# A change to a kernel

A Trainium2 kernel in Tile. Each change is traced through the code before it is run; then its result is given, and at the end why.

## The inputs

From the reference program:

~~~python
D_MODEL = 1024
BATCH = 1
SEQ = 512
DEPTH = 2
D_FF = 2816
FFN_HALF = 0.5
DN_HEAD_DIM = 128
DN_HEADS = D_MODEL // 128
DN_WIDTH = DN_HEADS * DN_HEAD_DIM
DN_CONV = 4
DN_CHUNK = 64
SB_HEAD_DIM = 128
SB_HEADS = D_MODEL // 128
SB_WIDTH = SB_HEADS * SB_HEAD_DIM
SB_BLOCK = 128
IN_SIZES = (3 * DN_WIDTH, DN_WIDTH, DN_HEADS, DN_HEADS, SB_WIDTH, SB_WIDTH, SB_WIDTH, D_MODEL, D_MODEL)
N_IN = 4 * DN_WIDTH + 2 * DN_HEADS + 3 * SB_WIDTH + 2 * D_MODEL
RMS_EPS = 1e-6
L2_EPS = 1e-6
kernel_name = "hybrid_deltanet_stickbreaking_macaron"
_drawn_inputs = setup_inputs
def setup_inputs(seed: int = 0) -> dict:
    key = jax.random.key(seed)
    ks = jax.random.split(key, 20)
    L = DEPTH
    def dense(k, shape, fan_in):
        return jax.random.normal(k, shape, jnp.float32) * (fan_in ** -0.5)
    def gain(k, shape):
        return 1.0 + 0.1 * jax.random.normal(k, shape, jnp.float32)
    dt = jnp.exp(jax.random.uniform(ks[8], (L, DN_HEADS), jnp.float32, math.log(1e-3), math.log(1e-1)))
    return {
        "x": jax.random.normal(ks[0], (BATCH, SEQ, D_MODEL), jnp.float32),
        "ffn1_norm": gain(ks[1], (L, D_MODEL)),
        "ffn1_w_in": dense(ks[2], (L, D_MODEL, 2 * D_FF), D_MODEL),
        "ffn1_w_out": dense(ks[3], (L, D_FF, D_MODEL), D_FF),
        "mix_norm": gain(ks[4], (L, D_MODEL)),
        "w_in": dense(ks[5], (L, D_MODEL, N_IN), D_MODEL),
        "dn_conv_w": dense(ks[6], (L, DN_CONV, 3 * DN_WIDTH), DN_CONV),
        "dn_a_log": jnp.log(jax.random.uniform(ks[7], (L, DN_HEADS), jnp.float32, 1.0, 16.0)),
        "dn_dt_bias": dt + jnp.log(-jnp.expm1(-dt)),
        "dn_out_norm": gain(ks[9], (L, DN_HEAD_DIM)),
        "sb_q_norm": gain(ks[10], (L, SB_HEAD_DIM)),
        "sb_k_norm": gain(ks[11], (L, SB_HEAD_DIM)),
        "w_branch_a": dense(ks[12], (L, DN_WIDTH, D_MODEL), DN_WIDTH),
        "w_branch_b": dense(ks[13], (L, SB_WIDTH, D_MODEL), SB_WIDTH),
        "w_out": dense(ks[14], (L, D_MODEL, D_MODEL), D_MODEL),
        "ffn2_norm": gain(ks[15], (L, D_MODEL)),
        "ffn2_w_in": dense(ks[16], (L, D_MODEL, 2 * D_FF), D_MODEL),
        "ffn2_w_out": dense(ks[17], (L, D_FF, D_MODEL), D_FF),
    }
def setup_inputs(seed=0):
    import zlib
    import numpy as np
    out = dict(_drawn_inputs(seed))
    spreads = {}
    factors = {}
    for name, (base, spread) in spreads.items():
        noise = np.random.default_rng([zlib.crc32(name.encode()), seed]).standard_normal(out[name].shape)
        drawn = base * np.exp(spread * noise) if base else spread * noise
        out[name] = __import__('jax').numpy.asarray(drawn.astype(out[name].dtype))
    for name, factor in factors.items():
        out[name] = (out[name] * factor).astype(out[name].dtype)
    return out
~~~

## The kernel

This version passes the check below. Parts that the changes do not touch are left out, as marked.

~~~python
import heapq
from contextlib import ExitStack
import concourse.bass as bass
import concourse.tile as tile
from concourse import mybir
from concourse._compat import with_exitstack
F32 = mybir.dt.float32
F32R = mybir.dt.float32r
AF = mybir.ActivationFunctionType
ALU = mybir.AluOpType
AX = mybir.AxisListType
PSUM = bass.MemoryType.PSUM
P = 128
SEQ = 512
NTB = SEQ // P
D = 1024
KD = D // P
DFF = 2816
KF = DFF // P
DEPTH = 2
# ... lines 21 to 33 stand in the diff
    HOP = 250.0
    def __init__(self, nc):
        self.t = 0.0
# ... lines 37 to 64 left out
    def spawn(self, chain, delay=0.0):
        self.n += 1
        heapq.heappush(self.q, (max(self.t, self.cur) + delay, self.n, chain))
    def step(self):
        ready, n, chain = heapq.heappop(self.q)
        self.cur = self.t = max(self.t, ready)
        self.last = None
        extra = next(chain, None)
        if extra is not None:
            heapq.heappush(self.q, (max(self.t, self.cur) + extra, n, chain))
        self.cur = self.t
    def tick(self):
        while self.q and self.q[0][0] <= self.t:
            self.step()
        self.cur = self.t
        self.last = None
    def until(self, done):
        while not done():
            self.step()
    def both(self, *chains):
        q = [(self.t, c) for c in chains]
        while q:
# ... lines 87 to 93 left out
            if extra is not None:
                q.append((max(self.t, self.cur) + extra, c))
    def after(self, ticket, chain):
        before = self.tickets.get(ticket)
        mine = self.tickets[ticket] = []
        def run():
            while before is not None and not before:
                yield 500
            yield from chain
            mine.append(True)
        return run()
    def idle(self, engine, limit=800):
        end = self.t + limit
        while self.free[engine] > self.t + 100 and self.t < end:
# ... lines 108 to 110 left out
    def done(self, ticket):
        return self.tickets.get(ticket) in (None, [True])
class Engine:
    def __init__(self, weave, name, engine):
        self.weave, self.name, self.engine = weave, name, engine
    def __getattr__(self, op):
# ... lines 117 to 119 left out
        def run(*args, **kw):
            aps = [a for a in list(args) + list(kw.values()) if hasattr(a, "shape")]
            sizes = []
            for a in aps:
                n = 1
                for d in a.shape[1:]:
                    n *= d
                sizes.append(n)
            self.weave.charge(self.name, op, sizes, aps)
            return f(*args, **kw)
        return run
class Trunk:
    def __init__(self, ctx, tc, depth, w):
        self.tc = tc
        self.nc = self.weave = Weave(tc.nc)
        self.w = w
        e = ctx.enter_context
        self.cst = e(tc.tile_pool(name="cst", bufs=1))
        self.xop = e(tc.tile_pool(name="xop", bufs=1))
        self.wp = e(tc.tile_pool(name="wp", bufs=3))
        dram = e(tc.tile_pool(name="scr", bufs=1, space=bass.MemoryType.DRAM))
# ... lines 141 to 146 stand in the diff
        self.acc = e(tc.tile_pool(name="acc", bufs=3, space=PSUM))
        self.dps = e(tc.tile_pool(name="dps", bufs=3, space=PSUM))
        self.sps = e(tc.tile_pool(name="sps", bufs=2, space=PSUM))
# ... lines 150 to 157 stand in the diff
        t = self.cst.tile([P, P], F32, name=name)
        nc.gpsimd.memset(t, val)
        nc.gpsimd.affine_select(out=t, in_=t, compare_op=compare, fill=0.0, base=base,
                                pattern=[[step, P]], channel_multiplier=cm)
        return t
    def column(self, name, ap):
        nc = self.nc
        rows = ap.shape[0]
        dst = self.cst.tile([P, rows], F32, name="v_" + name)
        for r0 in range(0, rows, P):
            n = min(P, rows - r0)
            t = self.stat.tile([P, P], F32, tag="sq", bufs=3, name="vt")
# ... lines 170 to 172 left out
            nc.vector.tensor_copy(dst[:, r0:r0 + n], ps[:, :n])
        self.vcol[name] = dst
    def constants(self, first):
# ... lines 176 to 182 left out
        self.column(*first)
    def more_constants(self, vecs, a_log, dt_bias):
# ... lines 185 to 202 left out
        n = DEPTH * HEADS
# ... lines 204 to 215 left out
    def open_x(self):
        self.xguard = self.tc.tile_pool(name="xres", bufs=1, side=RIGHT, reuse_waits="tile")
        xres = self.xguard.__enter__()
        self.x = [xres.tile([P, SEQ], F32, name=f"x{k}") for k in range(KD)]
    def close_x(self):
        self.xguard.__exit__(None, None, None)
        self.x = None
    def load_x(self, x):
        nc = self.nc
        self.open_x()
        with self.tc.tile_pool(name="xin", bufs=1) as xin:
            half = D // 2
            toks = []
            for h in range(2):
                tt = xin.tile([P, NTB, half], F32, name=f"xin{h}")
                nc.sync.dma_start(
                    tt, x[:, h * half:(h + 1) * half].rearrange("(t p) d -> p t d", p=P))
                toks.append(tt)
                self.feed(h)
            for k in range(KD):
                ps = self.dps.tile([P, SEQ], F32, tag="dp", name="xps")
                h, c0 = divmod(k * P, half)
# ... lines 238 to 244 stand in the diff
        self.r = None
        self.xh = [None] * KD
        self.xl = [None] * KD
    def after_x(self, k):
# ... lines 249 to 255 left out
        nc.scalar.activation(xh, xk, AF.Copy, scale=g)
        nc.vector.scalar_tensor_tensor(xl, xk, g, xh.bitcast(F32), op0=ALU.mult, op1=ALU.subtract)
        self.xh[k], self.xl[k] = xh, xl
        if k == 0:
            self.ssq = sq = self.stat.tile([P, SEQ], F32, tag="junk", name="ssq")
        else:
            sq = self.stat.tile([P, SEQ], F32, tag="sq", bufs=3, name="sq")
# ... lines 263 to 265 left out
        if k == KD - 1:
            self.weave.spawn(self.finish_norm(), 2500)
    def finish_norm(self):
# ... lines 269 to 271 left out
        y = self.stat.tile([P, SEQ], F32, tag="r", name="r")
        tmp = self.stat.tile([P, SEQ], F32, tag="sq", bufs=3, name="rtmp")
        nc.scalar.activation(tmp, ps, AF.Ln, scale=1.0 / D, bias=self.eps[:, 0:1])
        nc.scalar.activation(y, tmp, AF.Exp, scale=-0.5)
        nc.vector.tensor_scalar(tmp, ps, 1.0 / D, EPS, op0=ALU.mult, op1=ALU.add)
        nc.vector.tensor_mul(tmp, tmp, y)
        nc.vector.tensor_mul(tmp, tmp, y)
        nc.vector.tensor_scalar(tmp, tmp, -0.5, 1.5, op0=ALU.mult, op1=ALU.add)
        nc.vector.tensor_mul(y, y, tmp)
        self.r = y
        yield 0
    def need_r(self):
        self.weave.until(lambda: self.r is not None)
    def weight_order(self, depth):
        w = self.w
        def ffn(w_in, w_out):
            for f in range(KF):
                yield w_in, 0, KD, f * P, P
                yield w_in, 0, KD, DFF + f * P, P
            for n in range(KD):
                for k0, nk in OUT_SPLIT:
                    yield w_out, k0, nk, n * P, P
        for l in range(depth):
            yield from ffn(w["ffn1_in"][l], w["ffn1_out"][l])
            yield w["in"][l], 0, KD, 4 * D, P
            n = 0
            for kind, pr in ORDER:
                if kind == "D":
                    for h in (2 * pr, 2 * pr + 1):
                        for s in (1, 0, 2, 3):
                            yield w["in"][l], 0, KD, s * D + h * P, P
                elif kind == "S":
# ... lines 304 to 316 stand in the diff
    def fetch(self):
        c = next(self.chunks, None)
        if c is None:
            return
        src, k0, nk, c0, n = c
        raw = self.wp.tile([P, 1024 // n, n], F32, tag="raw", bufs=2, name="raw")[:, :nk, :]
        self.nc.sync.dma_start(
            raw, src[k0 * P:(k0 + nk) * P, c0:c0 + n].rearrange("(k p) n -> p k n", p=P))
# ... lines 325 to 330 stand in the diff
        wl = self.wp.tile([P, 1024 // n, n], F32R, tag="wl", bufs=3, name="wl")[:, :nk, :]
        yield from self.weave.idle("scalar")
        nc.scalar.activation(wh, raw, AF.Copy)
        yield 0
        yield from self.weave.idle("vector")
        nc.vector.tensor_tensor(wl, raw, wh.bitcast(F32), op=ALU.subtract)
        self.parts.append((wh, wl))
    def feed(self, n):
        self.fetch()
        self.ahead()
    def next_weights(self):
        self.weave.until(lambda: self.parts)
        return self.parts.pop(0)
    def ahead(self):
        def run():
            if self.raws:
                yield from self.convert()
                self.fetch()
        self.weave.spawn(self.weave.after("weights", run()))
    def mm3(self, ps, w, x, start, stop):
# ... lines 351 to 354 left out
        self.weave.tick()
    def proj(self, xs=None, units=1):
        xh, xl = xs or (self.xh, self.xl)
        ws, pss = [], []
        for u in range(units):
            wh, wl = self.next_weights()
# ... lines 361 to 375 stand in the diff
        out = [self.acc.tile([P, 2, 256], F32, tag="acc", name="pt") for _ in range(2)]
        for k0 in (0, 4):
            wh, wl = self.next_weights()
            for a in range(2):
                for b in range(2):
                    ts = slice((2 * a + b) * P, (2 * a + b + 1) * P)
                    ps = out[a][:, b, :]
                    for k in range(4):
                        st = k0 + k == 0 and b == 0
                        sp = k0 + k == KD - 1
                        xh, xl = self.xh[k0 + k][:, ts], self.xl[k0 + k][:, ts]
                        nc.tensor.matmul(ps, xh, wh[:, k, :], start=st, stop=False, skip_group_check=True)
                        nc.tensor.matmul(ps, xl, wh[:, k, :], start=False, stop=False, skip_group_check=True)
                        nc.tensor.matmul(ps, xh, wl[:, k, :], start=False, stop=sp, skip_group_check=True)
# ... lines 390 to 395 stand in the diff
        hh, hl = [], []
        first = self.proj(units=2)
        self.need_r()
        r = self.r
        for f in range(KF):
            pg = self.proj() if f else first[0]
# ... lines 402 to 405 left out
            pu = self.proj() if f else first[1]
            nc.vector.tensor_mul(t, pu, t)
            h = hid.tile([P, SEQ], F32R, name=f"hh{f}")
            l = hid.tile([P, SEQ], F32R, name=f"hl{f}")
            nc.scalar.activation(h, t, AF.Copy)
            nc.vector.tensor_tensor(l, t, h.bitcast(F32), op=ALU.subtract)
            hh.append(h)
            hl.append(l)
        for n in range(KD):
            ps = self.acc.tile([P, SEQ], F32, tag="acc", name="po")
            for (k0, nk) in OUT_SPLIT:
                wh, wl = self.next_weights()
                for k in range(nk):
                    f = k0 + k
# ... lines 420 to 425 stand in the diff
    def small_rsqrt(self, y, v, t):
        nc = self.nc
        nc.scalar.activation(y, v, AF.Ln)
# ... lines 429 to 434 left out
    def token_scalars(self, l, pb):
        nc = self.nc
        m = self.mx
# ... lines 438 to 455 left out
        sh = [P, NTB, HEADS]
# ... lines 457 to 463 left out
        L8 = DEPTH * HEADS
        dtb = self.adt[:, L8 + l * HEADS:L8 + (l + 1) * HEADS].unsqueeze(1).to_broadcast(sh)
        nea = self.nea[:, l * HEADS:(l + 1) * HEADS].unsqueeze(1).to_broadcast(sh)
# ... lines 467 to 483 left out
        pg = self.dps.tile([P, 2, NTB * HEADS], F32, tag="dp", name="g_ps")
# ... lines 485 to 487 left out
        gg = m.tile([P, 2, NTB, HEADS], F32, name="gg")
        nc.vector.tensor_copy(gg.rearrange("p a b h -> p a (b h)"), pg)
        self.eg = m.tile([P, 2, NTB, HEADS], F32, name="eg")
# ... lines 491 to 494 left out
        nc.vector.tensor_sub(self.wl_, gg[:, 1], gg[:, 0])
        nc.scalar.activation(self.wl_, self.wl_, AF.Exp)
        self.scalars = True
# ... lines 498 to 504 stand in the diff
        nc.vector.tensor_mul(cb[:, 3:], ps, self.r)
        cw = [self.vcol["conv"][:, l * 96 + t * 24 + ch:l * 96 + t * 24 + ch + 1] for t in range(4)]
        def taps():
            nc.scalar.activation(out, cb[:, 0:SEQ], AF.Copy, scale=cw[0])
            for t in range(1, 4):
# ... lines 510 to 516 stand in the diff
        self.weave.until(lambda: self.weave.done(("dn", pr % 2)))
        qkv = self.mx.tile([P, 2, 4, SEQ], F32, tag="qkv", bufs=2, name="qkv")
        ready = list(ready)
        for hh in range(2):
            h = 2 * pr + hh
            for i, s in enumerate((1, 0, 2)):
# ... lines 523 to 533 stand in the diff
            nc.scalar.activation(qkv[:, hh], qkv[:, hh], AF.Silu)
        nc.scalar.preload_act_table_set("natural_log_exp_and_others")
        self.weave.free["scalar"] += 2600
# ... lines 537 to 544 stand in the diff
        yield from self.weave.both(*[self.dn_out(st, l) for st in pair])
    def col(self, t, h):
        return t[:, :, h]
    def bc(self, ap):
        return ap.unsqueeze(2).to_broadcast([P, NTB, P])
    def dn_stage1(self, st):
        nc = self.nc
        m = self.mx
        h, qk, vt = st["h"], st["qk"], st["vt"]
        hh = h % 2
        nt = self.stat.tile([P, NTB, P], F32, tag="sq", bufs=3, name="nt")
        nc.gpsimd.tensor_tensor(nt, self.m_le.unsqueeze(1).to_broadcast([P, NTB, P]),
# ... lines 557 to 563 stand in the diff
                nc.tensor.transpose(pk[:, b, :], qk[:, w, b * P:(b + 1) * P], self.ident)
            sq = self.stat.tile([P, SEQ], F32, tag="junk", name="ksq")
            for b in range(NTB):
                nc.scalar.activation(sq[:, b * P:(b + 1) * P], pk[:, b, :], AF.Square,
                                     accum_out=sc[:, 3, w * NTB + b:w * NTB + b + 1])
            if w == 0:
                nc.scalar.copy(kw, pk)
# ... lines 571 to 577 stand in the diff
        yield from self.small_rsqrt(y, nk, t)
        rki, gam, wg, rq = sc[:, 3, 0:4], sc[:, 4, 0:4], sc[:, 5, 0:4], sc[:, 6, 0:4]
        nc.vector.tensor_mul(rki, nk[:, 0:4], y[:, 0:4])
# ... lines 581 to 583 left out
        nc.vector.tensor_scalar(rq, y[:, 4:8], P ** -0.5, None, op0=ALU.mult)
# ... lines 585 to 588 left out
            nc.tensor.transpose(pv[:, b, :], vt[:, b * P:(b + 1) * P], self.ident)
        vr = vt.rearrange("p (b i) -> p b i", b=NTB)
        nc.vector.tensor_tensor(vr, pv, self.bc(rki), op=ALU.mult)
# ... lines 592 to 599 stand in the diff
                b = 2 * b2 + bb
                nc.tensor.matmul(pq[:, bb], qk[:, 0, b * P:(b + 1) * P], qk[:, :, b * P:(b + 1) * P],
                                 start=True, stop=True)
            es = e[:, 2 * b2:2 * b2 + 2, :]
            nc.vector.scalar_tensor_tensor(lt[:, 2 * b2:2 * b2 + 2, :], pq[:, :, 0, :], -1.0, es,
# ... lines 605 to 664 stand in the diff
            p1 = self.stat.tile(mk, F32, tag="sq", bufs=3, name="p1")
            nc.scalar.copy(p1, pp)
            yield 0
            if lev == 0:
                pn = self.dps.tile(mk, F32, tag="dp", name="pn")
                for b in range(NTB):
                    nc.tensor.matmul(pn[:, b, :], tt[:, b, :], p1[:, b, :], start=True, stop=True)
                for j in (0, 64):
                    nc.vector.tensor_copy(tn[j + 32:j + 64, :, j:j + 32], pn[j + 32:j + 64, :, j:j + 32])
                self.weave.cur = self.weave.t
            pt = self.dps.tile(mk, F32, tag="dp", name="pt_")
            for b in range(NTB):
                nc.tensor.matmul(pt[:, b, :], p1[:, b, :], tt[:, b, :], start=True, stop=True)
            if lev == 0:
                for j in (0, 64):
                    nc.scalar.copy(tt[j:j + 32, :, j + 32:j + 64], pt[j:j + 32, :, j + 32:j + 64])
            else:
                nc.scalar.copy(tt[0:64, :, 64:128], pt[0:64, :, 64:128])
            yield 0
    def dn_recur(self, st):
        nc = self.nc
        m = self.mx
        h = st["h"]
        for b in range(NTB):
            ts = slice(b * P, (b + 1) * P)
            first, last = b == 0, b == NTB - 1
            if not first:
# ... lines 692 to 695 left out
                nc.vector.scalar_tensor_tensor(rhs, pa[:, 0, :], self.neg[:, b, h:h + 1], st["vr"][:, b, :],
                                               op0=ALU.mult, op1=ALU.add)
                qs = m.tile([P, P], F32, tag=f"qs{h % 2}", bufs=1, name="qs")
                nc.scalar.activation(qs, pa[:, 1, :], AF.Copy, scale=self.eg[:, 0, b, h:h + 1])
                yield 0
            else:
                rhs = st["vr"][:, 0, :]
            py = self.dps.tile([P, P], F32, tag="dp", name="py")
            nc.tensor.matmul(py, st["tt"][:, b, :], rhs, start=True, stop=True)
            y = m.tile([P, P], F32, tag=f"y{h % 2}", bufs=1, name="y")
            nc.scalar.copy(y, py)
            yield 0
            po = self.dps.tile([P, 2, P], F32, tag="dp", name="po_")
            if not last:
                nc.tensor.matmul(po[:, 1, :], st["kw"][:, b, :], y, start=True, stop=True)
            nc.tensor.matmul(po[:, 0, :], st["at"][:, b, :], y, start=True, stop=True)
            if not last:
                s = m.tile([P, P], F32, tag=f"s{h % 2}", bufs=2, name="s")
                if first:
# ... lines 715 to 719 left out
            if first:
                nc.scalar.copy(st["vr"][:, b, :], po[:, 0, :])
            else:
                nc.vector.tensor_add(st["vr"][:, b, :], po[:, 0, :], qs)
            yield 0
    def dn_out(self, st, l):
        nc = self.nc
        m = self.mx
        h, o, sc, rq = st["h"], st["vr"], st["sc"], st["rq"]
        ss, y, t, v = sc[:, 0, 0:4], sc[:, 1, 0:4], sc[:, 2, 0:4], sc[:, 7, 0:4]
        sq = self.stat.tile([P, NTB, P], F32, tag="junk", name="osq")
        for b in range(NTB):
            nc.scalar.activation(sq[:, b, :], o[:, b, :], AF.Square, accum_out=sc[:, 0, b:b + 1])
        yield 0
        nc.vector.tensor_mul(v, ss, rq)
        nc.vector.tensor_mul(v, v, rq)
        nc.vector.tensor_scalar(v, v, 1.0 / P, EPS, op0=ALU.mult, op1=ALU.add)
        yield 0
        yield from self.small_rsqrt(y, v, t)
        nc.vector.tensor_mul(y, y, rq)
        yield 0
        for b in range(NTB):
            nc.scalar.activation(o[:, b, :], o[:, b, :], AF.Copy, scale=sc[:, 1, b:b + 1])
# ... lines 743 to 746 left out
        oa = self.stat.tile([P, SEQ], F32, tag="out", bufs=3, name="oa")
        nc.vector.scalar_tensor_tensor(oa, po, self.vcol["dno"][:, l:l + 1], st["z"], op0=ALU.mult, op1=ALU.mult)
        nc.sync.dma_start(self.osp[0, h], oa)
        yield 0
# ... lines 751 to 757 stand in the diff
        for w in range(2):
            pts = self.proj_tm()
            raw = m.tile([P, NTB, 256], F32, tag=f"raw{w}", bufs=1, name="sraw")
            for a in range(2):
                rv = raw[:, 2 * a:2 * a + 2, :]
                sq = self.stat.tile([P, 2, 2, P], F32, tag="junk", name="sbsq")
                for b in range(2):
                    for hh in range(2):
                        nc.scalar.activation(sq[:, b, hh, :], pts[a][:, b, hh * P:(hh + 1) * P], AF.Square,
                                             accum_out=ss[:, 2 * a + b, 2 * w + hh:2 * w + hh + 1])
                nc.scalar.copy(rv, pts[a])
            raws.append(raw)
        st = dict(v=None)
        self.weave.spawn(self.weave.after("sb", self.sb_chain(l, pr, raws, ss, st)), 1500)
        pts = self.proj_tm()
        vh = m.tile([P, NTB, 256], F32R, tag="vh", bufs=1, name="vh")
        vl = m.tile([P, NTB, 256], F32R, tag="vl", bufs=1, name="vl")
        for b in range(NTB):
            src = pts[b // 2][:, b % 2, :]
            rc = self.rc[:, b:b + 1]
            nc.scalar.activation(vh[:, b, :], src, AF.Copy, scale=rc)
            nc.vector.scalar_tensor_tensor(vl[:, b, :], src, rc, vh[:, b, :].bitcast(F32),
                                           op0=ALU.mult, op1=ALU.subtract)
# ... lines 781 to 787 stand in the diff
        nc.vector.tensor_mul(v, ss, self.rr)
        nc.vector.tensor_scalar(v, v, EPS, None, op0=ALU.add)
        yield 0
        yield from self.small_rsqrt(y, v, t)
        nc.vector.tensor_tensor(y, y, self.rc.unsqueeze(2).to_broadcast([P, NTB, 4]), op=ALU.mult)
        yield 0
        for hh in range(2):
            for w in range(2):
                for b in range(NTB):
                    v = raws[w][:, b, hh * P:(hh + 1) * P]
                    s = y[:, b, 2 * w + hh:2 * w + hh + 1]
                    nc.scalar.activation(v, v, AF.Copy, scale=s)
                yield 0
# ... lines 801 to 807 stand in the diff
            ps = self.sps.tile([P, SEQ], F32, tag="sp", name="qk_ps")
            for b in range(NTB):
# ... lines 810 to 813 left out
            nc.scalar.activation(hi, ps, AF.Copy, scale=g)
            yield 0
            nc.vector.scalar_tensor_tensor(lo, ps, g, hi.bitcast(F32), op0=ALU.mult, op1=ALU.subtract)
            fm.append((hi, lo))
# ... lines 818 to 820 left out
        yield from self.weave.both(*[self.sb_weights(g, grp, fm, a, free) for g, grp in enumerate(self.SBG)])
        while st["v"] is None:
# ... lines 823 to 825 left out
        for i, (first, blocks) in enumerate(((P, ((3, 3), (2, 2))), (0, ((1, 1),)), (0, ((0, 0),)))):
            ps = self.sps.tile([P, SEQ], F32, tag="sp", name="at_ps")
            o = first
# ... lines 829 to 832 left out
            if i == 0:
                hi, lo = self.ah3
# ... lines 835 to 837 left out
            nc.scalar.activation(hi[:, first:o], ps[:, first:o], AF.Copy)
            yield 0
            nc.vector.tensor_tensor(lo[:, first:o], ps[:, first:o], hi[:, first:o].bitcast(F32), op=ALU.subtract)
            fm.append((hi, lo))
            yield 0
        po = self.sps.tile([P, SEQ], F32, tag="sp", name="sbo_ps")
        for n, (j, t0, src, c0) in enumerate(((3, 256, 2, 0), (2, 256, 2, 256), (1, 128, 3, 0), (0, 0, 4, 0))):
            hi, lo = fm[src]
            cols = slice(c0, c0 + SEQ - t0)
            v_h, v_l = vh[:, j, cs], vl[:, j, cs]
            dst = po[:, t0:]
            nc.tensor.matmul(dst, v_h, hi[:, cols], start=n == 0, stop=False, skip_group_check=True)
            nc.tensor.matmul(dst, v_h, lo[:, cols], start=False, stop=False, skip_group_check=True)
            nc.tensor.matmul(dst, v_l, hi[:, cols], start=False, stop=n == 3, skip_group_check=True)
            yield 0
        ob = self.stat.tile([P, SEQ], F32, tag="out", bufs=3, name="ob")
        nc.scalar.copy(ob, po)
        nc.sync.dma_start(self.osp[1, h], ob)
# ... lines 856 to 862 stand in the diff
        ps = self.sps.tile([P, SEQ], F32, tag="sp", name="z_ps")
        for n, (b, c0, keys) in enumerate(grp):
            w = max(keys, 256)
            bs = slice(b * P, (b + 1) * P)
            dst = ps[:, c0:c0 + w]
            nc.tensor.matmul(dst, qh[:, bs], kh[:, :w], start=n == 0, stop=False, skip_group_check=True)
            nc.tensor.matmul(dst, qh[:, bs], kl[:, :w], start=False, stop=False, skip_group_check=True)
            nc.tensor.matmul(dst, ql[:, bs], kh[:, :w], start=False, stop=True, skip_group_check=True)
        wd = sum(keys for _, _, keys in grp)
# ... lines 872 to 884 left out
        free.append(g)
# ... lines 886 to 889 left out
    def split(self, pool, src, tag):
        nc = self.nc
        hi = pool.tile([P, SEQ], F32R, tag=tag + "h", bufs=KD, name="sph_")
        lo = pool.tile([P, SEQ], F32R, tag=tag + "l", bufs=KD, name="spl_")
        nc.scalar.activation(hi, src, AF.Copy)
        nc.vector.tensor_tensor(lo, src, hi.bitcast(F32), op=ALU.subtract)
        return hi, lo
    def gate(self, n):
        nc = self.nc
        t = self.stat.tile([P, SEQ], F32, tag="out", bufs=3, name="gt")
        nc.vector.tensor_mul(t, self.proj(), self.r)
        nc.sync.dma_start(self.gsp[n], t)
    def branch(self, mg, i, out):
        ts = []
        for h in range(HEADS + 2):
            if h < HEADS:
                t = mg.tile([P, SEQ], F32, tag="of", bufs=4, name="of")
                self.nc.sync.dma_start(t, self.osp[i, h])
                ts.append(t)
            if h > 1:
# ... lines 910 to 916 stand in the diff
    def mixer(self, l, gain_next):
# ... lines 918 to 975 stand in the diff
            for n in range(KD):
                po = first[n] if n < 2 else self.proj(ms)
                nc.vector.tensor_add(self.x[n], self.x[n], po)
                self.after_x(n)
    def store_x(self, out, n):
# ... lines 981 to 984 left out
        t = self.stat.tile([P, NTB, P], F32, tag="out", bufs=3, name="xo")
        nc.scalar.copy(t, ps)
        nc.sync.dma_start(out[:, n * P:(n + 1) * P].rearrange("(t p) c -> p t c", p=P), t)
@with_exitstack
def hybrid_trunk(ctx, tc, x, ffn1_norm, ffn1_w_in, ffn1_w_out, mix_norm, w_in, dn_conv_w, dn_a_log,
# ... lines 990 to 996 left out
    def gains(name, l):
        return lambda k: T.vcol[name][:, l * KD + k:l * KD + k + 1]
# ... lines 999 to 1003 left out
    T.weave.spawn(T.more_constants([
# ... lines 1005 to 1008 left out
    for l in range(depth):
# ... lines 1010 to 1017 left out
        with tc.tile_pool(name="hid", bufs=1, reuse_waits="tile") as hid:
# ... lines 1019 to 1021 left out
        with tc.tile_pool(name="hid", bufs=1, reuse_waits="tile") as hid:
# ... lines 1023 to 1026 left out
def kernel(**inputs):
# ... lines 1028 to 1030 left out
    from concourse import mybir as _mybir
    from concourse.bass_utils import run_bass_kernel_spmd as _run
    nc = _bacc.Bacc("TRN2", target_bir_lowering=False, num_devices=1)
    arrays, args = {}, []
    for name in _INS:
        a = _np.ascontiguousarray(inputs[name])
        if a.dtype.kind in "iu":
            a = a.astype(_np.int64)
        arrays[f"in_{name}_dram"] = a
        args.append(nc.dram_tensor(f"in_{name}_dram", a.shape, _mybir.dt.from_np(a.dtype), kind="ExternalInput").ap())
    for i, (shape, dtype) in enumerate(_OUTS):
        dt = _mybir.dt.from_np(_np.dtype(dtype))
        args.append(nc.dram_tensor(f"out_{i}_dram", shape, dt, kind="ExternalOutput").ap())
# ... lines 1044 to 1048 left out
~~~

## The check

Each version is built for the chip and then run in the instruction-level simulator with its race detector on. The run must end, and the outputs must be finite and agree with the reference within bounds. A version can fail by a data race, a semaphore race, a deadlock, NaN or inf, wrong values, a read of memory that it has not written, or a refusal by the build. The simulator fills memory that was never written with NaN and refuses most reads of bytes that still belong to an earlier tile. Tile gives a tile its slot at its first write; tiles of one tag take their slots in the order in which the code first writes them, while other ready work may be reordered; a deadlock over slots is found when the kernel is built.

## Change 1, to the kernel above

~~~diff
--- before.py
+++ after.py
@@ -21,13 +21,14 @@
 HEADS = 8
 EPS = 1e-6
 FAR = 1e30
+DMA = 2300
 N_SB = 4 * D + 16
 N_GA = N_SB + 3 * D
 N_GB = N_GA + D
 LEFT, RIGHT = "left", "right"
-ORDER = (("D", 0), ("S", 0), ("D", 1), ("G", 4), ("S", 1), ("D", 2), ("G", 4), ("S", 2), ("D", 3), ("G", 2), ("S", 3))
+ORDER = (("D", 0), ("S", 0), ("D", 1), ("G", 3), ("S", 1), ("D", 2), ("G", 3), ("S", 2), ("D", 3), ("S", 3), ("G", 4),
+         ("C", 0), ("G", 3), ("B", 8))
 NG = 2 * KD
-TAIL = 5
 OUT_SPLIT = ((0, 8), (8, 8), (16, 6))
 class Weave:
     COST = {"tensor": (0, 0.42), "vector": (90, 1.04), "scalar": (110, 0.84), "gpsimd": (120, 1.3)}
@@ -141,6 +142,7 @@
         self.scr_in = dram.tile([32, 32, 32], F32, name="scr_in")
         self.scr_out = dram.tile([32, 32, 32], F32, name="scr_out")
         self.osp = dram.tile([2, KD, P, SEQ], F32, name="osp")
+        self.ysp = dram.tile([KD, P, SEQ], F32, name="ysp")
         self.gsp = dram.tile([NG, P, SEQ], F32, name="gsp")
         self.xsp = dram.tile([KD, P, SEQ], F32, name="xsp")
         self.stat = e(tc.tile_pool(name="stat", bufs=1))
@@ -150,8 +152,9 @@
         self.chunks = self.weight_order(depth)
         self.raws = []
         self.parts = []
+        self.split_ = self.used = 0
         self.r = None
-        self.convs = 0
+        self.convs = self.conv_done = 0
         self.dn_busy = False
     def select(self, name, compare, base, cm, step, val=1.0):
         nc = self.nc
@@ -238,7 +241,9 @@
                 for t in range(NTB):
                     nc.tensor.transpose(ps[:, t * P:(t + 1) * P], toks[h][:, t, c0:c0 + P], self.ident)
                 nc.vector.tensor_copy(self.x[k], ps)
+                self.weave.tick()
                 self.after_x(k)
+                self.weave.tick()
     def begin_norm(self, gain, spill=False):
         self.gain = gain
         self.spill = spill
@@ -304,13 +309,16 @@
                     for s in range(3):
                         for k0 in (0, 4):
                             yield w["in"][l], k0, 4, N_SB + s * D + pr * 2 * P, 2 * P
-                else:
+                elif kind == "G":
                     for _ in range(pr):
                         yield w["in"][l], 0, KD, N_GA + n * P, P
                         n += 1
+                elif kind == "B":
+                    for k in range(KD):
+                        yield w["b"][l], 0, KD, k * P, P
             for n in range(n, NG):
                 yield w["in"][l], 0, KD, N_GA + n * P, P
-            for m in ("a", "b", "out"):
+            for m in ("a", "out"):
                 for n in range(KD):
                     yield w[m][l], 0, KD, n * P, P
             yield from ffn(w["ffn2_in"][l], w["ffn2_out"][l])
@@ -325,6 +333,9 @@
         self.raws.append(raw)
     def convert(self):
         nc = self.nc
+        while self.split_ - self.used >= 3:
+            yield 300
+        self.split_ += 1
         raw = self.raws.pop(0)
         nk, n = raw.shape[1:]
         wh = self.wp.tile([P, 1024 // n, n], F32R, tag="wh", bufs=3, name="wh")[:, :nk, :]
@@ -361,15 +372,17 @@
             ps = self.acc.tile([P, SEQ], F32, tag="acc", name="pf")
             last = KD if units == 1 else KD - 1
             for k in range(last):
+                if k == 2:
+                    self.ahead()
+                self.used += k == KD - 1
                 self.mm3(ps, (wh[:, k, :], wl[:, k, :]), (xh[k], xl[k]), k == 0, k == KD - 1)
-                if k == 1:
-                    self.ahead()
             ws.append((wh, wl))
             pss.append(ps)
         if units > 1:
             k = KD - 1
             for (wh, wl), ps in zip(ws, pss):
                 self.mm3(ps, (wh[:, k, :], wl[:, k, :]), (xh[k], xl[k]), False, True)
+            self.used += units
         return pss if units > 1 else pss[0]
     def proj_tm(self):
         nc = self.nc
@@ -390,6 +403,7 @@
                         self.weave.tick()
                     if (a, b) == (0, 0):
                         self.ahead()
+            self.used += 1
         return out
     def ffn(self, hid, finish):
         nc = self.nc
@@ -420,6 +434,7 @@
                     self.mm3(ps, (wh[:, k, :], wl[:, k, :]), (hh[f], hl[f]), f == 0, f == KF - 1)
                     if k == 1:
                         self.ahead()
+                self.used += 1
             nc.vector.scalar_tensor_tensor(
                 self.x[n], ps, 0.5, self.x[n], op0=ALU.mult, op1=ALU.add)
             finish(n)
@@ -498,7 +513,7 @@
         yield 0
     def conv(self, ps, l, ch, out):
         nc = self.nc
-        self.weave.until(lambda: self.convs < 3)
+        self.weave.until(lambda: self.convs < self.conv_done + 3)
         self.convs += 1
         cb = self.mx.tile([P, SEQ + 3], F32, tag="cb", bufs=3, name="cb")
         nc.gpsimd.memset(cb[:, 0:3], 0.0)
@@ -510,7 +525,7 @@
                 yield 0
                 yield from self.weave.idle("vector")
                 nc.vector.scalar_tensor_tensor(out, cb[:, t:t + SEQ], cw[t], out, op0=ALU.mult, op1=ALU.add)
-            self.convs -= 1
+            self.conv_done += 1
         self.weave.spawn(self.weave.after("conv", taps()))
     def dn_pair(self, l, pr, ready=()):
         nc = self.nc
@@ -523,11 +538,12 @@
                 ps = ready.pop(0) if ready else self.proj()
                 self.conv(ps, l, s * 8 + h, qkv[:, hh, i, :])
             nc.vector.tensor_mul(qkv[:, hh, 3, :], self.proj(), self.r)
-        chain = self.weave.after(("dn", pr % 2), self.dn_chain(l, pr, qkv))
+        chain = self.weave.after(("dn", pr % 2), self.dn_chain(l, pr, qkv, self.convs))
         self.weave.spawn(chain, 1500)
-    def dn_chain(self, l, pr, qkv):
-        nc = self.nc
-        while self.dn_busy or not (self.scalars and self.convs == 0):
+    def dn_chain(self, l, pr, qkv, convs):
+        nc = self.nc
+        m = self.mx
+        while self.dn_busy or not self.scalars or self.conv_done < convs:
             yield 300
         self.dn_busy = True
         for hh in range(2):
@@ -537,8 +553,18 @@
         yield 1300
         pair = [dict(h=2 * pr + hh, qk=qkv[:, hh, 0:2, :], vt=qkv[:, hh, 2, :], z=qkv[:, hh, 3, :])
                 for hh in range(2)]
+        shape = [P, 2, NTB, P]
+        for name in ("lt", "at", "kw"):
+            t = m.tile(shape, F32, tag=name, name=name)
+            for hh in range(2):
+                pair[hh][name] = t[:, hh]
+            if name == "lt":
+                lt = t
+        e = m.tile(shape, F32, tag="tt", name="e")
+        for hh in range(2):
+            pair[hh]["e"] = e[:, hh]
         yield from self.weave.both(*[self.dn_stage1(st) for st in pair])
-        yield from self.dn_inverse(pair)
+        yield from self.dn_inverse(pair, lt)
         yield from self.weave.both(*[self.dn_levels(st) for st in pair])
         yield from self.weave.both(*[self.dn_recur(st) for st in pair])
         self.dn_busy = False
@@ -557,7 +583,7 @@
                                 self.bc(self.col(self.g, h)), op=ALU.mult)
         sc = m.tile([P, 8, 2 * NTB], F32, tag=f"dsc{hh}", bufs=2, name="dsc")
         nk, y, t = sc[:, 0], sc[:, 1], sc[:, 2]
-        kw = m.tile([P, NTB, P], F32, tag="kw", bufs=2, name="kw")
+        kw, lt, at, e = st["kw"], st["lt"], st["at"], st["e"]
         for w in (1, 0):
             pk = self.dps.tile([P, NTB, P], F32, tag="dp", name="pk")
             for b in range(NTB):
@@ -571,7 +597,6 @@
             yield 0
         pd = self.dps.tile([P, NTB, P], F32, tag="dp", name="pd")
         nc.tensor.matmul(pd, self.m_gt, nt, start=True, stop=True)
-        e = m.tile([P, NTB, P], F32, tag="tt", bufs=2, name="e")
         nc.scalar.activation(e, pd, AF.Exp)
         nc.vector.tensor_scalar(nk, sc[:, 3], EPS, None, op0=ALU.add)
         yield 0
@@ -592,8 +617,6 @@
         yield 0
         nc.vector.tensor_tensor(kw, kw, self.bc(wg), op=ALU.mult)
         yield 0
-        lt = m.tile([P, NTB, P], F32, tag="lt", bufs=2, name="lt")
-        at = m.tile([P, NTB, P], F32, tag="at", bufs=2, name="at")
         for b2 in range(2):
             pq = self.dps.tile([P, 2, 2, P], F32, tag="dp", name="pq")
             for bb in range(2):
@@ -605,60 +628,62 @@
                                            op0=ALU.mult, op1=ALU.mult)
             nc.vector.tensor_tensor(at[:, 2 * b2:2 * b2 + 2, :], pq[:, :, 1, :], es, op=ALU.mult)
             yield 0
-        for b in range(4):
-            dst = self.scr_in[hh * 16:hh * 16 + 16].rearrange("(c b) j i -> b j c i", b=4)[b]
-            nc.sync.dma_start(dst, lt[32 * b:32 * b + 32, :, 32 * b:32 * b + 32])
-        yield 0
         nc.gpsimd.affine_select(out=at, in_=at, compare_op=ALU.is_ge, fill=0.0, base=0,
                                 pattern=[[0, NTB], [1, P]], channel_multiplier=-1)
+        st.update(sc=sc, vr=vr, rq=rq)
+    def dn_inverse(self, pair, lt):
+        nc = self.nc
+        m = self.mx
+        two = 2 * NTB
+        lg = lt.rearrange("p h b i -> p (h b) i")
+        c = m.tile([P, two, 32], F32, tag="dg", name="ltc")
+        for b in range(4):
+            nc.scalar.copy(c[32 * b:32 * b + 32], lg[32 * b:32 * b + 32, :, 32 * b:32 * b + 32])
+        yield 0
+        nc.sync.dma_start(self.scr_in.rearrange("(g b) j i -> (b j) g i", b=4), c)
         for j in (0, 64):
-            nc.gpsimd.tensor_copy(self.ct[hh][j:j + 32, :, j + 32:j + 64], lt[j:j + 32, :, j + 32:j + 64])
-        st.update(sc=sc, kw=kw, vr=vr, lt=lt, at=at, rq=rq)
-    def dn_inverse(self, pair):
-        nc = self.nc
-        m = self.mx
-        yield 2500
-        x = m.tile([P, 32, 32], F32, tag="ix", bufs=1, name="ix")
+            nc.gpsimd.tensor_copy(self.ct[j:j + 32, :, j + 32:j + 64], lg[j:j + 32, :, j + 32:j + 64])
+        nc.gpsimd.memset(lg[0:64, :, 0:64], 0.0)
+        nc.gpsimd.memset(lg[64:128], 0.0)
+        yield DMA
+        x = m.tile([P, 32, 32], F32, tag="ix", name="ix")
         for q in range(4):
             nc.sync.dma_start(x[32 * q:32 * q + 32], self.scr_in)
-        t = m.tile([P, 8, 32], F32, tag="it", bufs=1, name="it")
+        t = m.tile([P, 8, 32], F32, tag="it", name="it")
         nc.vector.tensor_copy(t, self.i0)
-        for st in pair:
-            nc.gpsimd.memset(st["lt"][0:64, :, 0:64], 0.0)
-            nc.gpsimd.memset(st["lt"][64:128], 0.0)
+        yield DMA + 1500
         nc.gpsimd.memset(x.rearrange("p j i -> p (j i)")[:, ::33], 1.0)
-        yield 2500
         for i in range(1, 32):
-            tmp = m.tile([P, 8, 32], F32, tag="itmp", bufs=1, name="itmp")
+            tmp = m.tile([P, 8, 32], F32, tag="itmp", name="itmp")
             nc.vector.tensor_tensor(
                 tmp[:, :, :i + 1], t[:, :, :i + 1],
                 x[:, :i + 1, i].unsqueeze(1).to_broadcast([P, 8, i + 1]), op=ALU.mult)
             nc.vector.tensor_reduce(t[:, :, i], tmp[:, :, :i + 1], axis=AX.X, op=ALU.add)
             if i % 3 == 0:
                 yield 0
+        yield 0
         for q in range(4):
             nc.sync.dma_start(self.scr_out[:, 8 * q:8 * q + 8, :], t[32 * q:32 * q + 32])
-        tns = m.tile([P, 2, NTB, P], F32, tag="ix", bufs=1, name="tn")
-        for st in pair:
-            hh = st["h"] % 2
-            tt = m.tile([P, NTB, P], F32, tag="tt", bufs=2, name="tt")
-            nc.gpsimd.memset(tt, 0.0)
-            st["tn"] = tns[:, hh]
-            st["tt"] = tt
-        yield 2500
-        for st in pair:
-            hh, tt = st["h"] % 2, st["tt"]
-            for b in range(4):
-                s = self.scr_out[hh * 16:hh * 16 + 16].rearrange("(c b) j i -> b j c i", b=4)[b]
-                nc.sync.dma_start(tt[32 * b:32 * b + 32, :, 32 * b:32 * b + 32], s)
-        yield 3000
+        yield DMA + 1500
+        c = m.tile([P, two, 32], F32, tag="dg", name="ttc")
+        nc.sync.dma_start(c, self.scr_out.rearrange("(g b) j i -> (b j) g i", b=4))
+        tt = m.tile([P, two, P], F32, tag="tt", name="tt")
+        nc.gpsimd.memset(tt, 0.0)
+        yield DMA
+        for b in range(4):
+            nc.scalar.copy(tt[32 * b:32 * b + 32, :, 32 * b:32 * b + 32], c[32 * b:32 * b + 32])
+        yield 0
+        tn = m.tile([P, two, P], F32, tag="ix", name="tn")
+        nc.vector.transpose(tn.rearrange("p b i -> p (b i)"), tt.rearrange("p b i -> p (b i)"))
+        for hh, st in enumerate(pair):
+            hs = slice(hh * NTB, hh * NTB + NTB)
+            st.update(tt=tt[:, hs], tn=tn[:, hs], ct=self.ct[:, hs])
+        yield 0
     def dn_levels(self, st):
         nc = self.nc
         tt, tn = st["tt"], st["tn"]
-        nc.vector.transpose(tn.rearrange("p b i -> p (b i)"), tt.rearrange("p b i -> p (b i)"))
-        yield 0
         mk = [P, NTB, P]
-        for lev, c in enumerate((self.ct[st["h"] % 2], st["lt"])):
+        for lev, c in enumerate((st["ct"], st["lt"])):
             pp = self.dps.tile(mk, F32, tag="dp", name="pp")
             for b in range(NTB):
                 nc.tensor.matmul(pp[:, b, :], c[:, b, :], tn[:, b, :], start=True, stop=True)
@@ -751,7 +776,7 @@
     SBG = (((3, 0, 512),), ((2, 0, 384),), ((1, 0, 256), (0, 256, 128)))
     def sb_pair(self, l, pr):
         nc = self.nc
-        m = self.mx
+        m = self.sb
         self.weave.until(lambda: self.weave.done("sb"))
         raws = []
         ss = m.tile([P, NTB, 4], F32, tag="sbss", bufs=1, name="sbss")
@@ -781,7 +806,7 @@
         st["v"] = vh, vl
     def sb_chain(self, l, pr, raws, ss, st):
         nc = self.nc
-        m = self.mx
+        m = self.sb
         v = m.tile([P, NTB, 4], F32, tag="sbv", bufs=1, name="sbv")
         y = m.tile([P, NTB, 4], F32, tag="sby", bufs=1, name="sby")
         t = m.tile([P, NTB, 4], F32, tag="sbt", bufs=1, name="sbt")
@@ -801,7 +826,7 @@
             yield from self.sb_head(l, pr * 2 + hh, hh, raws, st)
     def sb_head(self, l, h, hh, raws, st):
         nc = self.nc
-        m = self.mx
+        m = self.sb
         cs = slice(hh * P, (hh + 1) * P)
         fm = []
         for w in range(2):
@@ -856,7 +881,7 @@
         yield 0
     def sb_weights(self, g, grp, fm, a, free):
         nc = self.nc
-        m = self.mx
+        m = self.sb
         (qh, ql), (kh, kl) = fm[:2]
         while g == 2 and not free:
             yield 300
@@ -910,7 +935,7 @@
                 out.append(self.split(mg, ts[h - 2], "o" + "ab"[i]))
             yield 1200
     def load_gate(self, mg, n):
-        t = mg.tile([P, SEQ], F32, tag="gl", bufs=3, name="gl")
+        t = mg.tile([P, SEQ], F32, tag="gl", bufs=6, name="gl")
         self.nc.sync.dma_start(t, self.gsp[n])
         self.nc.scalar.activation(t, t, AF.Sigmoid)
         return t
@@ -918,58 +943,63 @@
         nc, tc = self.nc, self.tc
         gates = 0
         with tc.tile_pool(name="mx", bufs=1, reuse_waits="tile") as self.mx:
-            m = self.mx
-            self.ct = [m.tile([P, NTB, P], F32, name=f"ct{hh}") for hh in range(2)]
-            for t in self.ct:
-                nc.gpsimd.memset(t, 0.0)
-            self.ah3 = [m.tile([P, SEQ], F32R, name=f"ah3{i}") for i in range(2)]
+            sb = tc.tile_pool(name="sb", bufs=1, reuse_waits="tile")
+            self.sb = sb.__enter__()
+            self.ct = self.mx.tile([P, 2 * NTB, P], F32, name="ct")
+            nc.gpsimd.memset(self.ct, 0.0)
+            self.ah3 = [self.sb.tile([P, SEQ], F32R, name=f"ah3{i}") for i in range(2)]
             for t in self.ah3:
-                nc.scalar.activation(t[:, :P], self.ct[0][:, 0, :], AF.Copy)
+                nc.scalar.activation(t[:, :P], self.ct[:, 0, :], AF.Copy)
             self.scalars = False
             first = self.proj(units=2)
             self.need_r()
             self.weave.spawn(self.token_scalars(l, first[0]), 500)
-            for kind, pr in ORDER:
-                if kind == "S":
-                    self.sb_pair(l, pr)
-                elif kind == "D":
-                    self.dn_pair(l, pr, first[1:])
+            ob = []
+            for kind, n in ORDER:
+                if kind == "D":
+                    self.dn_pair(l, n, first[1:])
                     first = ()
-                else:
-                    for _ in range(pr):
+                elif kind == "S":
+                    self.sb_pair(l, n)
+                elif kind == "G":
+                    for _ in range(n):
                         self.gate(gates)
                         gates += 1
-            while gates < NG - TAIL:
-                self.gate(gates)
-                gates += 1
+                elif kind == "C":
+                    self.weave.until(lambda: self.weave.done("sb"))
+                    sb.__exit__(None, None, None)
+                    sb = tc.tile_pool(name="mb", bufs=1, reuse_waits="tile")
+                    self.weave.spawn(self.branch(sb.__enter__(), 1, ob))
+                else:
+                    self.weave.until(lambda: len(ob) == HEADS)
+                    obs = [[p[i] for p in ob] for i in range(2)]
+                    for k in range(n):
+                        t = self.stat.tile([P, SEQ], F32, tag="out", bufs=3, name="yb")
+                        nc.scalar.copy(t, self.proj(obs))
+                        nc.sync.dma_start(self.ysp[k], t)
             while self.weave.q:
                 self.weave.step()
+            sb.__exit__(None, None, None)
         with tc.tile_pool(name="mg", bufs=1, reuse_waits="tile") as mg:
-            oa, ob = [], []
+            oa = []
             self.weave.spawn(self.branch(mg, 0, oa))
             while gates < NG:
                 self.gate(gates)
                 gates += 1
             self.weave.until(lambda: len(oa) == HEADS)
             oa = [[p[i] for p in oa] for i in range(2)]
-            self.weave.spawn(self.branch(mg, 1, ob))
-            m = []
-            for n in range(KD):
-                g = self.load_gate(mg, n)
-                t = mg.tile([P, SEQ], F32, name=f"m{n}")
-                nc.vector.tensor_mul(t, self.proj(oa), g)
-                m.append(t)
-            self.weave.until(lambda: len(ob) == HEADS)
-            ob = [[p[i] for p in ob] for i in range(2)]
             self.open_x()
             for k in range(KD):
                 nc.sync.dma_start(self.x[k], self.xsp[k])
             ms = []
             for n in range(KD):
-                g = self.load_gate(mg, KD + n)
-                nc.vector.tensor_mul(g, self.proj(ob), g)
-                nc.gpsimd.tensor_add(m[n], m[n], g)
-                ms.append(self.split(mg, m[n], "oa"))
+                ga, gb = self.load_gate(mg, n), self.load_gate(mg, KD + n)
+                yb = mg.tile([P, SEQ], F32, tag="yb", bufs=2, name="yb")
+                nc.sync.dma_start(yb, self.ysp[n])
+                nc.gpsimd.tensor_mul(yb, yb, gb)
+                nc.vector.tensor_mul(ga, self.proj(oa), ga)
+                nc.gpsimd.tensor_add(ga, ga, yb)
+                ms.append(self.split(mg, ga, "m"))
             ms = [[p[i] for p in ms] for i in range(2)]
             self.begin_norm(gain_next)
             first = self.proj(ms, units=2)
~~~

### Trace

1. Hunks in order.
- `DMA = 2300`; `ORDER` gains C and B, gates 3+3+4+3; `TAIL` removed.
- DRAM tile `ysp` [8,128,512].
- Counters `split_`, `used`, `conv_done`.
- Two `tick()` calls in `load_x`.
- `weight_order`: `w["b"]` moves into B; the tail is a, out.
- `convert` throttled; `used` raised in `proj`, `proj_tm`, `ffn`; `ahead` at k==2.
- `conv` and `dn_chain` count upward.
- `lt`, `at`, `kw`, `e` become one [P,2,4,128] tile per pair, bufs 1; `e` on tag "tt".
- `dn_inverse`: staging tag "dg", one DMA each way, joint `ct`, `tt`, `tn`, one transpose.
- Stick-breaking tiles move to pool `sb`.
- "gl" bufs 3→6.
- `mixer`: pools `sb` and `mb`, branch b spilled through `ysp`, merge rewritten.

2. Do weight chunks match their consumers? Both sides walk `ORDER`. G yields 13 gate chunks, n = 0..12; C yields none and consumes none; B yields 8 chunks of `w["b"]` for 8 `self.proj(obs)`. The tail yields gates 13..15 for `while gates < NG`, then 8 of a for `proj(oa)`, then 8 of out. The B branch loops on `k`, so `n` stays 13. The streams agree.

3. Can the throttle spin for ever? `load_x` spawns two `ahead`s, so `split_` = 2 and `used` = 0.
- First `proj(units=2)`: u=0 takes c0; its `ahead` sees 2−0 < 3 and converts c2. u=1 takes c1; its `ahead` sees 3−0 and yields until `self.used += units` gives 2.
- Middle chunk j: `used` = j, `split_` ≤ j+2, so the convert proceeds.
- When `parts` is empty, at most one chunk is held unfinished, so `next_weights` is always served.
- At `while self.weave.q` every consumed chunk has been counted, so the queue drains.

With units=1, `used` rises just before the last `mm3`; the printed `tick()` is the last line of `mm3`, and its matmul lines are left out. At most three `wh`/`wl` pairs are live against bufs=3.

4. The new ticks in `load_x` start `convert` for c0, up to its ScalarE copy; c2 and c3 are fetched into "raw" (bufs 2) later, each fetch after the convert that reads the slot's previous tile. What else is queued at that point is left out.

5. Conv counters. `convs < conv_done + 3` is the old in-flight limit for "cb" bufs 3. Taps run serially under ticket "conv". Pair 0 snapshots 6, pair 1 snapshots 12, the last pair of layer 1 snapshots 48. `conv_done >= convs` therefore means this pair's six taps are emitted before the Silu reads `qkv`.

6. Single-slot tags: does a new tile wait on a reader emitted later?
- "tt": `e` is written by the Exp and last read in the `es` products of `dn_stage1`; `memset(tt, 0.0)` comes after both heads finish. The next pair's `e` follows `dn_recur`, since `self.dn_busy = False` is set only after it.
- "lt" is last read in `dn_levels`, "at" and "kw" in `dn_recur`; both are before the next pair starts.
- `dn_out` reads only `vr`, `z` and `sc`, all with bufs 2.
- "dg": `ltc` is read by the DMA to `scr_in`, then `ttc` is written.
- "ix": `x` is last read at i=31, then `tn` is written.

Every predecessor's readers come first in the code, so no slot cycle forms.

7. Index map of the staging. The old row was hh·16 + c·4 + b. The new pattern `"(g b) j i -> (b j) g i"` with g = hh·4 + c gives row 4g + b, the same row. Check hh=1, c=2, b=3: g=6, row 27 = 16+8+3. The `(b j)` merge is valid: b steps 1024 elements = 32 × the j step of 32. `c[32b+j, g, i]` holds `lg[32b+j, g, 32b+i]`. All four partition blocks of `c` are written, so the DMA reads only written bytes. The SBUF side takes partitions from dim 0 only, and the blocking sits on the DRAM side, as the Trainium skill's page "DMA: Bandwidth & Descriptors" requires. The return path mirrors this, and `scr_out` is fully written by four DMAs of 8 rows of j.

8. Order around `lg`. The ScalarE copies and the GpSimd copies into `ct` read `lg` before `memset(lg[0:64, :, 0:64])` and `memset(lg[64:128])` in the code. The Trainium skill's page "GPSIMD Engine Reference" warns that consecutive Pool instructions are no barrier between cores. All these accesses are on pool tiles outside any critical section, so Tile's dependency tracking orders them. Block [0:64, 64:128] survives for level 1. `ct` is zeroed at creation, and `ah3` reads `self.ct[:, 0, :]` while it is still zero.

9. Operand legality. The scalar copies start at partitions 0/32/64/96, with source and destination on the same partitions. The DVE transpose works on 32×32 blocks; 128×1024 divides evenly, `tt` is fully memset first and `tn` is fully written. Slices `hs` = 0:4 and 4:8 restore the per-head [P,4,128] shapes. GpSimd's `tensor_mul(yb, yb, gb)` and `tensor_add(ga, ga, yb)` touch SBUF only; the PSUM reads stay on ScalarE and VectorE.

10. Pool swap. C waits for `done("sb")`, so head 7's `osp[1, 7]` store and all `sb` accesses are emitted before `sb.__exit__`. `mb` opens in its place with `reuse_waits="tile"` and closes before `mx`, in stack order. B waits for `len(ob) == HEADS`; "obh"/"obl" have 8 slots for 8 live tiles. Each "out" tile `yb` is freed by its own DMA.

11. Merge. `ysp[0..7]` is written in B and read in `mg`. `gsp[8..15]` is complete once gates 13..15 run, ahead of the loop. The result ga·proj(oa) + gb·yb equals the old sum. "gl" takes two tiles per trip against 6 slots; "mh"/"ml" hold 8 of 8.

12. Space in KiB per partition.
- `mg` was m 16 + oa 32 + ob 32 + of 8 + gl 6 = 94; it is now 32 + 32 + 8 + 12 + 4 = 88.
- `mx` visible: qkv 32, cb 6, lt/at/kw/tt 16, ct 4, ix 4, it/itmp/dg 3 = 65, plus a few KiB of small tiles.
- `mb` = 8 + 32 = 40, so `mx` + `mb` is about 110, level with the old `mg` + `xres` = 94 + 16.
- `mx` + `sb` grows only by the 1 KiB of "dg".

The sizes in `sb` and `cst` are left out, so the total cannot be formed.

13. Weighing. No fault follows from the printed lines. The open risk is SBUF space during `mx`, where growth is small. The riskiest new access is `mb` reusing the bytes of `sb` while the last DeltaNet chain still runs. It is closed by `self.weave.until(lambda: self.weave.done("sb"))` ahead of `sb.__exit__`. The version is forecast to pass.

Verdict before the run: it passes the check (chance of passing: 80 in 100).

### Result

The version passed the check.

## Why change 1 passed

A near version deadlocked:

~~~text
DeadlockException: Deadlock detected!
Tile wh_287 (needed by I-289, InstActivation from kernel.py::130) is waiting for a slot of tag 'wh' (without tag= or offset=, a tile's tag is its name) of pool 'wp' (bufs=3); all of that tag's slots are held by wh_165, wh_238, wh_266.
Tile raw_311 (needed by I-312, InstDMACopy from kernel.py::330) is waiting for a slot of tag 'raw' (without tag= or offset=, a tile's tag is its name) of pool 'wp' (bufs=2); all of that tag's slots are held by raw_260, raw_276.
If the tiles on a line above must be live at the same time, raise bufs= for their tag or give some of them another tag.
  line 1066, in kernel: with _tile.TileContext(nc) as tc:
~~~

From that version to this one:

~~~diff
--- before.py
+++ after.py
@@ -153,4 +153,5 @@
         self.raws = []
         self.parts = []
+        self.split_ = self.used = 0
         self.r = None
         self.convs = self.conv_done = 0
@@ -333,4 +334,7 @@
     def convert(self):
         nc = self.nc
+        while self.split_ - self.used >= 3:
+            yield 300
+        self.split_ += 1
         raw = self.raws.pop(0)
         nk, n = raw.shape[1:]
@@ -369,7 +373,8 @@
             last = KD if units == 1 else KD - 1
             for k in range(last):
+                if k == 2:
+                    self.ahead()
+                self.used += k == KD - 1
                 self.mm3(ps, (wh[:, k, :], wl[:, k, :]), (xh[k], xl[k]), k == 0, k == KD - 1)
-                if k == 1:
-                    self.ahead()
             ws.append((wh, wl))
             pss.append(ps)
@@ -378,4 +383,5 @@
             for (wh, wl), ps in zip(ws, pss):
                 self.mm3(ps, (wh[:, k, :], wl[:, k, :]), (xh[k], xl[k]), False, True)
+            self.used += units
         return pss if units > 1 else pss[0]
     def proj_tm(self):
@@ -398,4 +404,5 @@
                     if (a, b) == (0, 0):
                         self.ahead()
+            self.used += 1
         return out
     def ffn(self, hid, finish):
@@ -428,4 +435,5 @@
                     if k == 1:
                         self.ahead()
+                self.used += 1
             nc.vector.scalar_tensor_tensor(
                 self.x[n], ps, 0.5, self.x[n], op0=ALU.mult, op1=ALU.add)
~~~

The weakest place was the weight pipeline: "wh" and "wl" have `bufs=3`, and `load_x` now calls `self.weave.tick()`, so the convert of c0 can start before the first `proj(units=2)`. That call holds both its chunks until the deferred `mm3` at `k = KD - 1`, while each unit spawns an `ahead()`.

Without a throttle, u=0 can convert a third chunk and u=1 a fourth before the deferred `mm3` calls are emitted. The fourth `wh` write needs a slot, yet all three are held by tiles whose last readers are emitted later, likely behind work that itself waits for that write. The near version's message fits: `wh_287`, needed by the activation I-289, waits on wh_165, wh_238, wh_266, likely chunks 0, 1, 2. `raw_311` waiting on raw_260 and raw_276 is likely the same stall seen upstream.

The rule, from the message and the builder's slot order: the tiles of a tag that must be live at the same time must fit its `bufs`. `while self.split_ - self.used >= 3` keeps it: the fourth convert sees 3 − 0 and yields until `self.used += units` gives 2, after both deferred `mm3` calls.

The original kernel has the same unthrottled `convert`. There `load_x` had no ticks; that kernel passes the check, but its order there was not traced. The pass is a simulator result and settles nothing about the chip.

The trace in hindsight. The forecast was right. Step 3 decided it: it ran the first `proj(units=2)`, found the fourth convert held at 3 − 0 until `used` reached 2, and bounded live `wh`/`wl` pairs at three. It asked whether the throttle could spin, and did not state that a fourth live `wh` can deadlock without it. Step 3 rested on the left-out matmul lines of `mm3`, step 4 on a left-out queue, step 12 on left-out sizes in `sb` and `cst`. The result settles the SBUF space doubt and, for the simulator, the reuse of `sb` bytes by `mb`.

To carry over. When a change lets a prefetch or convert chain run earlier, count the live tiles of each ring tag at the point where a consumer holds several with a deferred last read, as `proj(units=2)` does. Find the line that keeps that count within `bufs`.
